# A change to a kernel

A Trainium2 kernel in Tile for eight cores. Each change is traced through the code before it is run; then its result is given, and at the end why.

## The inputs

From the reference program:

~~~python
D_MODEL = 1024
BATCH = 1
SEQ = 512
DEPTH = 1
CHUNK = 64
HEAD_DIM = 64
N_HEADS_A = 8
N_HEADS_B = 8
WIDTH_A = N_HEADS_A * HEAD_DIM
WIDTH_B = N_HEADS_B * HEAD_DIM
Q_BLOCK = 128
LEFT_CHUNKS = 8
BAND_CHUNKS = LEFT_CHUNKS + 1
BAND = BAND_CHUNKS * CHUNK
REL_CLIP = 128
N_REL = 2 * REL_CLIP + 1
D_FF = 2816
EPS = 1e-6
N_MOD = 9
FORGET_BIAS_CENTER = 3.0
NEG_INF = -1e30
IN_SIZES = (WIDTH_A, WIDTH_A, WIDTH_A, N_HEADS_A, WIDTH_B, WIDTH_B, WIDTH_B, D_MODEL, D_MODEL)
IN_COLS = sum(IN_SIZES)
kernel_name = "hybrid_fox_chunkrel_macaron_block"
_drawn_inputs = setup_float32
def setup_float32(seed: int = 0) -> dict:
    key = jax.random.key(0)
    ks = jax.random.split(key, 24)
    nrm = lambda k, shape, s: jax.random.normal(k, shape, jnp.float32) * s
    L, D = DEPTH, D_MODEL
    return {
        "x": nrm(ks[0], (BATCH, SEQ, D), 1.0),
        "c": nrm(ks[1], (BATCH, D), 1.0),
        "ada_w": nrm(ks[2], (L, D, N_MOD * D), 0.5 * D ** -0.5),
        "ada_b": nrm(ks[3], (L, N_MOD * D), 0.02),
        "norm_ffn1": 1.0 + nrm(ks[4], (L, D), 0.05),
        "ffn1_w_gate": nrm(ks[5], (L, D, D_FF), D ** -0.5),
        "ffn1_w_up": nrm(ks[6], (L, D, D_FF), D ** -0.5),
        "ffn1_w_down": nrm(ks[7], (L, D_FF, D), D_FF ** -0.5),
        "norm_mix": 1.0 + nrm(ks[8], (L, D), 0.05),
        "mix_w_in": nrm(ks[9], (L, D, IN_COLS), D ** -0.5),
        "forget_b": FORGET_BIAS_CENTER + nrm(ks[10], (L, N_HEADS_A), 0.1),
        "branch_gate_b": nrm(ks[11], (L, 2 * D), 0.02),
        "rel_bias": nrm(ks[12], (L, N_HEADS_B, N_REL), 0.5),
        "branch_w_a": nrm(ks[13], (L, WIDTH_A, D), WIDTH_A ** -0.5),
        "branch_w_b": nrm(ks[14], (L, WIDTH_B, D), WIDTH_B ** -0.5),
        "mix_w_out": nrm(ks[15], (L, D, D), D ** -0.5),
        "norm_ffn2": 1.0 + nrm(ks[16], (L, D), 0.05),
        "ffn2_w_gate": nrm(ks[17], (L, D, D_FF), D ** -0.5),
        "ffn2_w_up": nrm(ks[18], (L, D, D_FF), D ** -0.5),
        "ffn2_w_down": nrm(ks[19], (L, D_FF, D), D_FF ** -0.5),
        "final_norm": 1.0 + nrm(ks[20], (D,), 0.05),
    }
def setup_float32(seed=0):
    import zlib
    import numpy as np
    out = dict(_drawn_inputs(seed))
    spreads = {}
    factors = {'ada_b': 4.029,
     'norm_ffn1': 7.643,
     'norm_mix': 8.0,
     'forget_b': 64.0,
     'branch_gate_b': 50.826,
     'rel_bias': 5.314,
     'norm_ffn2': 7.763}
    for name, (base, spread) in spreads.items():
        noise = np.random.default_rng([zlib.crc32(name.encode()), seed]).standard_normal(out[name].shape)
        drawn = base * np.exp(spread * noise) if base else spread * noise
        out[name] = __import__('jax').numpy.asarray(drawn.astype(out[name].dtype))
    for name, factor in factors.items():
        out[name] = (out[name] * factor).astype(out[name].dtype)
    return out
def setup_inputs():
    return {k: jnp.asarray(v).astype(jnp.bfloat16) for k, v in setup_float32(0).items()}
~~~

## The kernel

This version passes the check below. Parts that the changes do not touch are left out, as marked.

~~~python
from concourse import mybir, bass
BF = mybir.dt.bfloat16
FH = mybir.dt.float16
F32 = mybir.dt.float32
I32 = mybir.dt.int32
AF = mybir.ActivationFunctionType
ALU = mybir.AluOpType
AX = mybir.AxisListType
G8 = [list(range(8))]
CORES = ("core_a", "core_b", "hbm")
NEG = -1.0e30
EPS = 1e-6
def input_shard_spec():
    return {
        "c": (None, CORES),
        "ada_w": (None, CORES, None),
        "ffn1_w_gate": (None, None, CORES),
        "ffn1_w_up": (None, None, CORES),
        "ffn1_w_down": (None, CORES, None),
        "ffn2_w_gate": (None, None, CORES),
        "ffn2_w_up": (None, None, CORES),
        "ffn2_w_down": (None, CORES, None),
# ... lines 23 to 28 left out
def kernel(tc, ins, outs):
    nc = tc.nc
    V, S, T, P, SP = nc.vector, nc.scalar, nc.tensor, nc.gpsimd, nc.sync
    x = ins["x"][0]
    out = outs[0][0]
    from contextlib import ExitStack
    es = ExitStack()
    with es:
        sb = es.enter_context(tc.sbuf_pool(name="sb", bufs=1))
        wk = es.enter_context(tc.sbuf_pool(name="wk", bufs=3))
        pa = es.enter_context(tc.psum_pool(name="pa", bufs=6))
        pm = es.enter_context(tc.psum_pool(name="pm", bufs=2))
        def A(name, shape, dt=BF, tag=None):
            return sb.tile(shape, dt, name=name, tag=tag or name)
        def psa(shape=(128, 512), dt=F32):
            return pa.tile(list(shape), dt, name="psa", tag="a")
        def psd(shape=(128, 2, 256), dt=F32):
            return pa.tile(list(shape), dt, name="psd", tag="a")
        def psm(shape=(128, 512), dt=F32):
            return pm.tile(list(shape), dt, name="psm", tag="m")
        def sync_on(d, on):
            if on is not None:
                tc.add_manual_dep(d.ins, on.ins.name, mybir.DependencyInfo(mybir.DependencyClass.Sync, mybir.DependencyReason.DATA), reason="load window")
            return d
        def ld(dst, src, on=None):
            return sync_on(SP.dma_start(out=dst, in_=src), on)
        c_raw = A("c_raw", [128, 1])
        adaw = A("adaw", [128, 9216], tag="big0")
        vec = A("vec", [96, 128])
        vecg = A("vecg", [2, 128])
        xn = [A("xn0", [128, 2, 1024], tag="xn0")]
        w1 = A("w1", [128, 2 * 2816 + 3072], tag="big1")
        wg1 = w1[:, 0:2816].rearrange("p (t n) -> p t n", t=8)
        wu1 = w1[:, 2816:5632].rearrange("p (t n) -> p t n", t=8)
        wd1 = w1[:, 5632:8704].rearrange("p (t n) -> p t n", t=3)
        wg2, wu2 = A("wg2", [128, 8, 352]), A("wu2", [128, 8, 352])
        wd2 = A("wd2", [128, 3, 1024])
        xo = A("xo", [32, 2, 1024])
        fb = A("fb", [128, 1])
        E = A("E", [128, 384])
        wq, wkk, wv, wga, wgb = (A(n, [128, 8, w]) for n, w in (("wq", 128), ("wkk", 128), ("wv", 128), ("wga", 128), ("wgb", 128)))
        wf = A("wf", [128, 8, 32])
        wbr = A("wbr", [128, 8, 128])
        wo = A("wo", [128, 1024])
        TT = A("TT", [128, 256])
        dscr = nc.dram_tensor("toep", [128 * 384], BF)
        xr = x.rearrange("(t p) n -> p t n", p=128)
        win = ins["mix_w_in"][0].rearrange("(t p) n -> p t n", p=128)
        bgr = ins["branch_gate_b"][0]
        def kn(name):
            return ins[name][0].rearrange("(t p) n -> p t n", p=128)
        ones = A("ones", [128, 128])
        V.memset(ones[:], 1.0)
# ... lines 82 to 86 left out
        MA = A("MA", [128, 128])
        P.affine_select(out=MA[:], in_=zero[:, 0:128], pattern=[[-1, 128]], compare_op=ALU.is_ge, fill=NEG, base=0, channel_multiplier=1)
        MAT = A("MAT", [128, 128])
# ... lines 90 to 108 left out
        def rsqrt_act(dst, ss, shape):
            v = wk.tile(shape, F32, name="rsl")
            S.activation(v[:], ss, AF.Ln, scale=1.0 / 1024.0, bias=epsc[:])
            S.activation(dst, v[:], AF.Exp, scale=-0.5)
        def rsqrt(dst, ss, shape):
            v = wk.tile(shape, F32, name="rsv")
            t = wk.tile(shape, F32, name="rst")
            V.tensor_scalar(v[:], ss, 1.0 / 1024.0, EPS, op0=ALU.mult, op1=ALU.add)
            V.tensor_scalar(dst.bitcast(I32), v[:].bitcast(I32), -0.5, 1597463007.0, op0=ALU.mult, op1=ALU.add)
            for _ in range(2):
                V.tensor_tensor(t[:], dst, dst, op=ALU.mult)
                V.scalar_tensor_tensor(t[:], t[:], -0.5, v[:], op0=ALU.mult, op1=ALU.mult)
                V.scalar_tensor_tensor(dst, t[:], 1.5, dst, op0=ALU.add, op1=ALU.mult)
        def sends(stream, *parts):
            sins = [p[2] for p in parts if p[0] == "rs"]
            with tc.collective(replica_groups=G8, shared_outs=[p[1] for p in parts], shared_ins=sins, sems=len(parts), stream=stream) as cc:
                for (kind, dst, src), sem in zip(parts, cc.sems):
                    if kind == "ag":
                        inc = cc.remote_dma_broadcast_einops(dst, src, remote_sem=sem, repeat="R p f -> S p R f")
                    elif kind == "a2a":
                        inc = cc.remote_dma_broadcast_einops(dst, src, remote_sem=sem, rearrange="R p S f -> S p R f")
                    else:
                        inc = cc.remote_dma_broadcast_einops(dst, src, remote_sem=sem, reduce="R p S f -> S p f", op=ALU.add)
                    cc.wait_inc(sem, inc, acquire=[dst], acquire_for_writing=[src] if kind == "rs" else [])
        def allgather(dst, src, stream):
            sends(stream, ("ag", dst, src))
        def warm(n, cols=512):
            if n <= 0:
                return
            pw = psd((128, 512))
            for i in range(n):
                T.matmul(pw[:, 0:cols], lhsT=ones[:], rhs=zero[:, 0:cols], start=True, stop=True)
        def bc_d(ap):
            return ap.unsqueeze(2).to_broadcast([128, ap.shape[1], 32])
        def bc_c(ap):
            return ap.unsqueeze(1).to_broadcast([128, 4, 32])
# ... lines 145 to 148 left out
        gate = [A(f"gate{i}", [128, 8], F32) for i in range(3)]
        gbias = A("gbias", [128, 2], F32)
        def sh(i):
            return mod[:, 24 * i:24 * i + 8]
        class Mods:
            def __init__(self, j0, j1):
                self.j0, self.j1, self.n = j0, j1, (j1 - j0) * 8
            def send(self):
                n, j0 = self.n, self.j0
                pmod = psm((128, 64))
                for i in range(n):
                    col = j0 * 8 + i
                    T.matmul(pmod[:, i:i + 1], lhsT=adaw[:, col * 128:(col + 1) * 128], rhs=cact[:], start=True, stop=True)
                mp = A(f"mp{j0}", [128, n], F32)
                self.ev = V.tensor_copy(mp[:], pmod[:, 0:n])
                self.mall = A(f"mall{j0}", [128, 8, n], F32)
                allgather(self.mall[:], mp[:], "m")
                return self.ev
            def recv0(self):
                self.ms = ms = A(f"ms{self.j0}", [128, self.n], F32)
                V.tensor_reduce(ms[:], self.mall[:].rearrange("p r j -> p j r"), axis=AX.X, op=ALU.add)
            def recv(self):
                j0, j1 = self.j0, self.j1
                if not hasattr(self, "ms"):
                    self.recv0()
                ms = self.ms
                return V.tensor_tensor(mod[:, j0 * 8:j1 * 8], ms[:], vecT[:, j0 * 8:j1 * 8], op=ALU.add)
        def make_gs(i):
            V.scalar_tensor_tensor(gs[i][:], mod[:, 24 * i + 8:24 * i + 16], 1.0, vecT[:, 72 + 8 * i:80 + 8 * i], op0=ALU.add, op1=ALU.mult)
        def make_gate(i):
            V.tensor_scalar(gate[i][:], mod[:, 24 * i + 16:24 * i + 24], 0.5, None, op0=ALU.mult)
# ... lines 180 to 182 left out
        h1 = A("h1", [128, 8, 256], FH)
        junk = A("junk", [128, 1024], tag="pT00")
        junk2 = A("junk2", [128, 1024], tag="pT01")
        def xsq(hh):
            t0, t1 = 2 * hh, 2 * hh + 1
            S.activation(junk[:], xn[hh][:, 0, :], AF.Square, accum_out=ssx[:, t0:t0 + 1])
            V.scalar_tensor_tensor(junk2[:], xn[hh][:, 1, :], 1.0, xn[hh][:, 1, :], op0=ALU.mult, op1=ALU.mult, accum_out=ssx[:, t1:t1 + 1])
        def xnorm(hh, f):
            t0 = 2 * hh
            f(rx[:, t0:t0 + 2], ssx[:, t0:t0 + 2], [128, 2])
            for t in (t0, t0 + 1):
                V.tensor_scalar(dg[:, t, :], ident[:], rx[:, t:t + 1], None, op0=ALU.mult)
        class MakeH1:
            def __init__(self, hh):
                self.hh = hh
            def mm(self):
                hh = self.hh
                self.pt = [psa((128, 2, 256)) for _ in range(4)]
                for d2 in range(4):
                    for k in range(2):
                        dt = 2 * d2 + k
                        for j in range(2):
                            T.matmul(self.pt[d2][:, k, j * 128:(j + 1) * 128], lhsT=xn[hh][:, j, dt * 128:(dt + 1) * 128], rhs=dg[:, 2 * hh + j, :], start=True, stop=True)
            def ew(self):
                hh = self.hh
                for d2 in range(4):
                    for k in range(2):
                        dt = 2 * d2 + k
                        dst = h1[:, dt, :]
                        src = self.pt[d2][:, k, :]
                        if d2 % 2 and (hh == 0 or d2 == 1):
                            V.tensor_scalar(dst, src, gs[0][:, dt:dt + 1], sh(0)[:, dt:dt + 1], op0=ALU.mult, op1=ALU.add)
                        else:
                            S.activation(dst, src, AF.Identity, scale=gs[0][:, dt:dt + 1], bias=sh(0)[:, dt:dt + 1])
        xres = [[A(f"xres{h}{i}", [128, 4, 32], F32) for i in range(2)] for h in range(2)]
        def load_res():
            for h in range(2):
                po = psm((128, 8, 32), BF)
                for dt in range(8):
                    T.transpose(po[:, dt, :], xo[:, h, dt * 128:(dt + 1) * 128], ident[0:32, 0:32])
                for i in range(2):
                    S.activation(xres[h][i][:], po[:, 4 * i:4 * i + 4, :], AF.Copy)
        class OwnNorm:
            def stat(self):
                self.ss = A("oss", [32, 1], F32)
                self.rs = A("ors", [32, 1], F32)
                V.scalar_tensor_tensor(junk2[0:32, :], xo[:, 1, :], 1.0, xo[:, 1, :], op0=ALU.mult, op1=ALU.mult, accum_out=self.ss[:])
                rsqrt(self.rs[:], self.ss[:], [32, 1])
                self.dg = A("odg", [32, 32], FH)
                V.tensor_scalar(self.dg[:], ident[0:32, 0:32], self.rs[:], None, op0=ALU.mult)
            def mm(self):
                self.p = psm((128, 8, 32))
                for dt in range(8):
                    T.matmul(self.p[:, dt, :], lhsT=xo[:, 1, dt * 128:(dt + 1) * 128], rhs=self.dg[:], start=True, stop=True)
            def gather(self):
                t = A("ott", [128, 8, 32], F32, tag="ht")
                V.tensor_tensor(t[:], self.p[:], bc_d(gs[0][:]), op=ALU.mult)
                hs = A("ohs", [128, 8, 32], FH)
                r = V.tensor_tensor(hs[:], t[:], bc_d(sh(0)), op=ALU.add)
                self.hT = hT = A("h1B", [128, 8, 256], FH)
                allgather(hT[:], hs[:].rearrange("p t c -> p (t c)"), "s1")
                return r
        SZ = [128, 128, 96]
        SEQ = [[0, 1, 2, 3], [4, 5, 6, 7]]
        PAR = [[0, 2, 4, 6], [1, 3, 5, 7]]
        def ybufs(n, tag):
            return [[A(f"y{n}{h}{i}", [128, 8, 4, 32], FH, tag=f"y{tag}{h}{i}") for i in range(2)] for h in range(2)]
        ybuf1, ybuf2, ybuf3 = ybufs(1, 1), ybufs(2, 2), ybufs(3, 1)
        class Ffn:
            def __init__(self, rhs, wg, wu, wd, gt, ybuf, nm, parts=SEQ):
                self.parts = parts
                self.rhs, self.w, self.wd, self.gt, self.ybuf = rhs, (wg, wu), wd, gt, ybuf
                self.act = A(f"act{nm}", [128, 3, 256], FH, tag=f"act{nm[1]}")
            def gu_k(self, p, m, ks):
                z = SZ[m]
                for g in range(2):
                    for kt in ks:
                        T.matmul(p[0:z, g, :], lhsT=self.w[g][:, kt, m * 128:m * 128 + z], rhs=self.rhs(kt), start=kt == 0 and g == 0, stop=kt == 7 and g == 1)
            def fin(self, p, m):
                z = SZ[m]
                sg = wk.tile([128, 256], FH, name="sg")
                S.activation(sg[0:z, :], p[0:z, 0, :], AF.Silu)
                return V.tensor_tensor(self.act[0:z, m, :], sg[0:z, :], p[0:z, 1, :], op=ALU.mult)
            def gu_g(self, m, ks=range(8)):
                if ks[0] == 0:
                    self.p = psa((128, 2, 256))
                z = SZ[m]
                for kt in ks:
                    T.matmul(self.p[0:z, 0, :], lhsT=self.w[0][:, kt, m * 128:m * 128 + z], rhs=self.rhs(kt), start=kt == 0, stop=False)
            def gu_u(self, m):
                z = SZ[m]
                for kt in range(8):
                    T.matmul(self.p[0:z, 1, :], lhsT=self.w[1][:, kt, m * 128:m * 128 + z], rhs=self.rhs(kt), start=False, stop=kt == 7)
                self.fin(self.p, m)
            def gu(self, *ms):
                for m in ms:
                    p = psa((128, 2, 256))
                    self.gu_k(p, m, range(8))
                    r = self.fin(p, m)
                return r
            def gu_ksplit(self, hooks):
                ps = [psa((128, 2, 256)) for _ in range(3)]
                for m in range(3):
                    self.gu_k(ps[m], m, range(0, 4))
                hooks[3]()
                for m in range(3):
                    self.gu_k(ps[m], m, range(4, 8))
                    r = self.fin(ps[m], m)
                    if hooks[m]:
                        hooks[m]()
                return r
            def down(self, *qs, hook=None, fine=False):
                last = None
                for q in qs:
                    dts = self.parts[q]
                    if fine:
                        ps = [psa((128, 256)) for _ in range(4)]
                        for i, dt in enumerate(dts):
                            for m in range(3):
                                z = SZ[m]
                                T.matmul(ps[i][:], lhsT=self.wd[0:z, m, dt * 128:(dt + 1) * 128], rhs=self.act[0:z, m, :], start=m == 0, stop=m == 2)
                        for i, dt in enumerate(dts):
                            evict_y(self.ybuf[q], i, ps[i][:], dt, self.gt, i % 2)
                        continue
                    ps = [psd(), psd()]
                    for ms in ((0, 1), (2,)):
                        for i in range(2):
                            for j in range(2):
                                dt = dts[2 * i + j]
                                for m in ms:
                                    z = SZ[m]
                                    T.matmul(ps[i][:, j, :], lhsT=self.wd[0:z, m, dt * 128:(dt + 1) * 128], rhs=self.act[0:z, m, :], start=m == 0 and j == 0, stop=m == 2 and j == 1)
                        if hook:
                            hook()
                            hook = None
                    for i in range(2):
                        for j in range(2):
                            last = evict_y(self.ybuf[q], 2 * i + j, ps[i][:, j, :], dts[2 * i + j], self.gt, i)
                return last
        def evict_y(yb, k, src, dt, gt, dve):
            src = src.rearrange("p (s c) -> p s c", c=32)
            if dve:
                return V.tensor_scalar(yb[:, :, k, :], src, gt[:, dt:dt + 1], None, op0=ALU.mult)
            return S.activation(yb[:, :, k, :], src, AF.Copy, scale=gt[:, dt:dt + 1])
        class Chain:
            def __init__(self, h, ybuf, xin, nm, gsc, shf):
                self.h, self.ybuf, self.xin, self.nm, self.gsc, self.shf = h, ybuf, xin, nm, gsc, shf
            def src(self):
                return [self.ybuf[i][:].rearrange("p s t c -> p s (t c)") for i in range(2)]
            def send_rs(self):
                self.r = [A(f"r{self.nm}{i}", [128, 4, 32], FH) for i in range(2)]
                sends(f"s{self.h}", *[("rs", self.r[i][:].rearrange("p t c -> p (t c)"), y) for i, y in enumerate(self.src())])
            def send(self):
                self.r8 = [A(f"r8{self.nm}{i}", [128, 8, 128], FH, tag=f"r8{self.h}{i}") for i in range(2)]
                sends(f"s{self.h}", *[("a2a", self.r8[i][:], y) for i, y in enumerate(self.src())])
            def sum(self, *ii):
                nm = self.nm
                if not hasattr(self, "x1"):
                    self.x1 = [A(f"x1{nm}{i}", [128, 4, 32], F32) for i in range(2)]
                    self.sq = [A(f"sq{nm}{i}", [128, 4, 32], tag=f"sq{i}") for i in range(2)]
                for i in ii or range(2):
                    ps = psm((128, 4, 32))
                    for r in range(8):
                        T.matmul(ps[:].rearrange("p t c -> p (t c)"), lhsT=identh[:], rhs=self.r8[i][:, r, :], start=r == 0, stop=r == 7)
                    V.tensor_tensor(self.x1[i][:], self.xin[i][:], ps[:], op=ALU.add)
                    S.activation(self.sq[i][:], self.x1[i][:], AF.Square)
            def pgs(self):
                nm = self.nm
                self.pg_ = [A(f"pg{nm}{i}", [128, 4, 32], F32, tag=f"pg{i}") for i in range(2)]
                for i in range(2):
                    V.tensor_tensor(self.pg_[i][:], self.x1[i][:], bc_d(self.gsc[:, 4 * i:4 * i + 4]), op=ALU.mult)
            def stats(self):
                self.pss = psm((128, 32))
                for dt in range(8):
                    T.matmul(self.pss[:], lhsT=ones[:], rhs=self.sq[dt // 4][:, dt % 4, :], start=dt == 0, stop=dt == 7)
            def norm_rs(self, f):
                if not hasattr(self, "pg_"):
                    self.pgs()
                self.rs_ = rs = A(f"rs{self.nm}", [128, 32], F32, tag="rs")
                f(rs[:], self.pss[:], [128, 32])
            def norm(self, f=None):
                nm = self.nm
                if f is not None:
                    self.norm_rs(f)
                self.hs = [A(f"hs{nm}{i}", [128, 4, 32], FH) for i in range(2)]
                for i in range(2):
                    ht_ = A(f"ht{nm}{i}", [128, 4, 32], F32, tag=f"ht{i}")
                    V.tensor_tensor(ht_[:], self.pg_[i][:], bc_c(self.rs_[:]), op=ALU.mult)
                    r = V.tensor_tensor(self.hs[i][:], ht_[:], bc_d(self.shf[:, 4 * i:4 * i + 4]), op=ALU.add)
                return r
            def gather(self, *more):
                hT = [A(f"hT{self.nm}{i}", [128, 8, 128], FH) for i in range(2)]
                sends(f"s{self.h}", *[("ag", hT[i][:], self.hs[i][:].rearrange("p t c -> p (t c)")) for i in range(2)], *more)
                return hT
        def rhs_of(hT):
            if isinstance(hT, list):
                return lambda kt: hT[kt // 4][:, :, (kt % 4) * 32:(kt % 4) * 32 + 32]
            return lambda kt: hT[:, :, kt * 32:(kt + 1) * 32]
        T0 = A("T0", [128, 2, 128])
        T2 = A("T2", [128, 128])
        def toeplitz():
            pt0 = psm((128, 2, 128), BF)
            for j in range(2):
                T.transpose(pt0[:, j, :], TT[:, j * 128:(j + 1) * 128], ident[:])
            V.tensor_copy(T0[:], pt0[:])
            V.tensor_copy(T2[:], E[:, 256:384])
        qT = A("qT", [128, 512], FH)
        kT = A("kT", [128, 512], FH)
        nF = A("nF", [128, 4], F32)
        nlf = A("nlf", [128, 4], F32)
        FRh = [A(f"FRh{h}", [6, 128]) for h in range(2)]
        at = [A(f"at{h}", [128, 8, 256], FH) for h in range(2)]
        oS = [A(f"oS{h}", [128, 256], FH) for h in range(2)]
        tg = [A(f"tg{h}", [128, 2, 256], FH) for h in range(2)]
        h2, h3 = [None, None, None], [None, None]
        HP = (slice(0, 64), slice(64, 128))
        class Mix:
            def __init__(self, h):
                self.h = h
                self.cs = slice(256 * h, 256 * h + 256)
            def forget_mm(self):
                rhs = rhs_of(h2[self.h])
                pf = psm((128, 256))
                for kt in range(8):
                    g = 32 * (kt % 4)
                    T.matmul(pf[g:g + 32, :], lhsT=wf[:, kt, :], rhs=rhs(kt), start=kt < 4, stop=kt >= 4)
                self.pfs = A(f"pfs{self.h}", [128, 256], F32, tag="pfs")
                return V.tensor_copy(self.pfs[:], pf[:])
            def forget_t(self):
                self.pf = psm((128, 2))
                for j in range(2):
                    T.matmul(self.pf[:, j:j + 1], lhsT=self.pfs[:, j * 128:(j + 1) * 128], rhs=onesf[:, 0:1], start=True, stop=True)
            def forget_ew(self):
                h = self.h
                fa = A(f"fa{h}", [128, 2], F32)
                V.tensor_scalar(fa[:], self.pf[:], fb[:], None, op0=ALU.add)
                u = A(f"u{h}", [128, 2], F32)
                S.activation(u[:], fa[:], AF.Abs)
                S.activation(u[:], u[:], AF.Exp, scale=-1.0)
                S.activation(u[:], u[:], AF.Ln, bias=1.0)
                V.tensor_scalar(fa[:], fa[:], 0.0, None, op0=ALU.min)
                V.tensor_tensor(nlf[:, 2 * h:2 * h + 2], u[:], fa[:], op=ALU.subtract)
            def forget_sum(self):
                h = self.h
                n0, n1 = nlf[:, 2 * h:2 * h + 1], nlf[:, 2 * h + 1:2 * h + 2]
                pc = psm((128, 2))
                T.matmul(pc[:], lhsT=tri[:], rhs=nlf[:, 2 * h:2 * h + 2], start=True, stop=False)
                if h == 1:
                    T.matmul(pc[:], lhsT=onesf[:], rhs=base[:], start=False, stop=False)
                T.matmul(pc[:, 1:2], lhsT=onesf[:], rhs=n0, start=False, stop=True)
                self.pc = pc
            def forget_hl(self):
# ... lines 435 to 445 left out
            def forget_tr(self):
                pft = psm((6, 128), BF)
                T.transpose(pft[:], self.hl[:].rearrange("p a b -> p (a b)"), ident[:])
                V.tensor_copy(FRh[self.h][:], pft[:])
            def proj(self, w, n=128):
                rhs = rhs_of(h2[self.h])
                p = psa((128, 256))
                for kt in range(8):
                    T.matmul(p[:], lhsT=w[:, kt, 0:128], rhs=rhs(kt), start=kt == 0, stop=kt == 7)
                return p
            def q(self):
                p = self.proj(wq)
                return S.activation(qT[:, self.cs], p[:], AF.Copy, scale=0.125)
            def k(self):
                p = self.proj(wkk)
                return V.tensor_copy(kT[:, self.cs], p[:])
            def v(self, ks=range(8)):
                rhs = rhs_of(h2[self.h])
                if ks[0] == 0:
# ... lines 465 to 470 left out
            def v_tr(self):
                h = self.h
                pvt = psm((128, 2, 2, 64), FH)
                for j in range(2):
                    T.transpose(pvt[:, j].rearrange("p a d -> p (a d)"), self.vT[:, j * 128:(j + 1) * 128], identh[:])
                return V.tensor_copy(va[:, 2 * h:2 * h + 2, :, 0:64], pvt[:])
            def gates_mm(self, *gg, ks=range(8)):
                rhs = rhs_of(h2[self.h])
                if not hasattr(self, "pg"):
# ... lines 480 to 485 left out
            def gates_ew(self):
                for g in range(2):
                    S.activation(tg[self.h][:, g, :], self.pg[g][:], AF.Tanh, scale=0.5, bias=gbias[:, g:g + 1])
            def scores(self, *js):
                for j in js:
                    self.scores_mm(j)
                    self.scores_ew(j)
# ... lines 493 to 511 left out
            def scores_ew(self, *js):
                for j in js:
                    ps = self.sc[j]
                    n = (2 * self.h + j + 1) * 128
                    nm = wk.tile([128, 2], F32, name="nmx")
                    for hd in (1, 0):
                        V.tensor_reduce(nm[:, hd:hd + 1], ps[hd][:, 0:n], axis=AX.X, op=ALU.max, negate=True)
                        S.activation(self.P[j][:, hd, 0:n], ps[hd][:, 0:n], AF.Exp, bias=nm[:, hd:hd + 1])
            def probs_t(self, *js):
                if not hasattr(self, "pt"):
                    self.pt = {}
                for j in js:
                    qt = 2 * self.h + j
                    for hd in (1, 0):
                        self.pt[j, hd] = pt = psa((128, 512), FH)
                        for kt in range(qt + 1):
                            T.transpose(pt[:, kt * 128:(kt + 1) * 128], self.P[j][:, hd, kt * 128:(kt + 1) * 128], identh[:])
            def probs_c(self, *js):
                for j in js:
                    qt = 2 * self.h + j
                    for hd in (1, 0):
                        pt = self.pt[j, hd]
                        dst = self.pT[j][:, hd, 0:qt + 1, :].rearrange("p a b -> p (a b)")
                        if hd:
                            V.tensor_copy(dst, pt[:, 0:(qt + 1) * 128])
                        else:
                            S.activation(dst, pt[:, 0:(qt + 1) * 128], AF.Copy)
# ... lines 539 to 548 left out
            def pv_ew(self):
                self.on = [None, None]
                for j in (1, 0):
                    po = self.po[j]
                    rd = wk.tile([128, 2], F32, name="rd")
                    V.reciprocal(rd[:], po[:, :, 64])
                    on = wk.tile([128, 2, 64], FH, name="on")
                    V.tensor_tensor(on[:], po[:, :, 0:64], rd[:].unsqueeze(2).to_broadcast([128, 2, 64]), op=ALU.mult)
                    self.on[j] = on
            def pv_tr(self):
                h = self.h
                pt = psm((128, 256), FH)
                for j in (1, 0):
                    T.transpose(pt[:, j * 128:(j + 1) * 128], self.on[j][:].rearrange("p a d -> p (a d)"), identh[:])
                V.tensor_copy(oS[h][:], pt[:])
                self.at_send = ("ag", at[h][:], oS[h][:])
            def out_mm(self):
                h = self.h
                self.py = py = [psa((128, 256)), psa((128, 256))]
                for r in range(8):
                    for g in range(2):
                        T.matmul(py[g][:], lhsT=wbr[HP[g], r, :], rhs=at[h][HP[g], r, :], start=r == 0, stop=r == 7)
            def out_ew(self):
                h, py = self.h, self.py
                m0, m1 = wk.tile([128, 256], FH, name="m0"), wk.tile([128, 256], FH, name="m1")
                V.scalar_tensor_tensor(m0[:], tg[h][:, 0, :], 1.0, py[0][:], op0=ALU.add, op1=ALU.mult)
                V.scalar_tensor_tensor(m1[:], tg[h][:, 1, :], 1.0, py[1][:], op0=ALU.add, op1=ALU.mult)
                self.mm = A(f"mm{h}", [128, 256], FH)
                return V.tensor_tensor(self.mm[:], m0[:], m1[:], op=ALU.add)
# ... lines 578 to 586 left out
        class Final:
            def __init__(self, h, ch):
                self.h, self.ch = h, ch
            def split(self):
                h, x1 = self.h, self.ch.xin
                self.xh = A(f"xh{h}", [128, 8, 32], FH)
                self.xl = A(f"xl{h}", [128, 8, 32], FH)
                for i in range(2):
                    V.tensor_copy(self.xh[:, 4 * i:4 * i + 4], x1[i][:])
                    V.tensor_tensor(self.xl[:, 4 * i:4 * i + 4], x1[i][:], self.xh[:, 4 * i:4 * i + 4], op=ALU.subtract)
            def res(self):
                self.ps = [psa((128, 128)) for _ in range(2)]
                for j in range(2):
                    for i, xx in enumerate((self.xh, self.xl)):
                        for g in range(4):
                            T.matmul(self.ps[j][32 * g:32 * g + 32, :], lhsT=xx[:, 2 * g + j, :], rhs=identh[:], start=i == 0, stop=False)
            def sum(self, j):
                ch = self.ch
                rr = [ch.r[j][:].rearrange("p t c -> p (t c)")] if hasattr(ch, "r") else [ch.r8[j][:, r, :] for r in range(8)]
                for r in rr:
                    for g in range(4):
                        T.matmul(self.ps[j][32 * g:32 * g + 32, :], lhsT=r[:, g * 32:g * 32 + 32], rhs=identh[:], start=False, stop=r is rr[-1])
            def norm(self, j):
                h = self.h
                if j == 0:
                    self.pf = [A(f"fpf{i}", [128, 128], F32) for i in range(2)]
                    self.ss = [A(f"fss{h}{i}", [128, 1], F32) for i in range(2)]
                jk = A(f"fjk{j}", [128, 128], F32)
                S.activation(jk[:], self.ps[j][:], AF.Square, accum_out=self.ss[j][:])
                V.tensor_tensor(self.pf[j][:], self.ps[j][:], fnB[:, j, :], op=ALU.mult)
            def norm_mm(self):
                h, ss = self.h, self.ss
                pss = psm((128, 1))
                for j in range(2):
                    T.matmul(pss[:], lhsT=B4[:], rhs=ss[j][:], start=j == 0, stop=j == 1)
                self.rs = A(f"frs{h}", [128, 1], F32)
                self.pss = pss
            def finish_rs(self, f):
                f(self.rs[:], self.pss[:], [128, 1])
            def finish(self, on=None):
                h = self.h
                of = A(f"of{h}", [128, 2, 128])
                V.tensor_scalar(of[:, 0, :], self.pf[0][:], self.rs[:], None, op0=ALU.mult)
                S.activation(of[:, 1, :], self.pf[1][:], AF.Copy, scale=self.rs[:])
                og = A(f"og{h}", [128, 8, 256], tag=f"og{h}")
                pp = [slice(0, 128)] if h == 0 else [slice(32 * g, 32 * g + 32) for g in range(4)]
                sends(f"s{h}", *[("ag", og[q], of[q].rearrange("p j f -> p (j f)")) for q in pp])
                self.og = og
            def store(self, on=None):
                h = self.h
                for g in range(4):
                    d = (SP if g % 2 == 0 or h == 0 else S).dma_start(out=out[256 * h:256 * h + 256, 256 * g:256 * g + 256].rearrange("(r p) d -> p r d", p=32), in_=self.og[32 * g:32 * g + 32])
                    sync_on(d, on if g == 0 else None)
        ET = mybir.EngineType
        with tc.manual_schedule(engines={ET.PE, ET.DVE, ET.Activation, ET.SP, ET.Pool}):
            LNEXP, SILU = "natural_log_exp_and_others", "silu_and_others"
            S.dma_start(out=c_raw[:], in_=ins["c"][0].rearrange("(p o) -> p o", o=1))
            S.dma_start(out=vec[0:72, :], in_=ins["ada_b"][0].rearrange("(a b) -> a b", b=128))
            for i, n in enumerate(("norm_ffn1", "norm_mix", "norm_ffn2")):
                S.dma_start(out=vec[72 + 8 * i:80 + 8 * i, :], in_=ins[n][0].rearrange("(a b) -> a b", b=128))
            S.preload_act_table_set(SILU)
            ld(adaw[:, 0:2048], ins["ada_w"][0][:, 0:2048])
            ld(xn[0][:], xr[:, 0:2, :])
            ld(wg1[:, 0:4, :], kn("ffn1_w_gate")[:, 0:4, :])
            ld(wu1[:, 0:4, :], kn("ffn1_w_up")[:, 0:4, :])
            pid = SP.partition_id()
            V.tensor_copy(identh[:], ident[:])
            S.activation(cact[:], c_raw[:], AF.Silu)
            S.preload_act_table_set(LNEXP)
            warm(9)
            M0, M1, M2 = Mods(0, 2), Mods(2, 5), Mods(5, 9)
            e0 = M0.send()
            warm(6)
            for n, w in (("ffn1_w_gate", wg1), ("ffn1_w_up", wu1)):
                ld(w[:, 4:8, :], kn(n)[:, 4:8, :], on=e0 if w is wg1 else None)
            ld(xo[:], x.rearrange("(h q) n -> q h n", h=2)[bass.ds(pid * 32, 32)])
            ld(adaw[:, 2048:5120], ins["ada_w"][0][:, 2048:5120])
            ld(wd1[:, 0:2, :], ins["ffn1_w_down"][0][0:256, :].rearrange("(t p) n -> p t n", p=128))
            ld(wd1[0:96, 2, :], ins["ffn1_w_down"][0][256:352, :])
            ld(E[:, 0:256], ins["rel_bias"][0, 0:1, 1:257].to_broadcast([128, 256]))
            ld(fb[:], ins["forget_b"][0:1, :].to_broadcast([128, 1]))
            ld(vecg[0:1, :], bgr[bass.ds(pid * 128, 128)].unsqueeze(0))
            ld(vecg[1:2, :], bgr[bass.ds(pid * 128 + 1024, 128)].unsqueeze(0))
            for g in range(4):
                ld(fnB[32 * g:32 * g + 32].rearrange("p a b -> p (a b)"), ins["final_norm"][256 * g:256 * g + 256].unsqueeze(0).to_broadcast([32, 256]))
            pv_ = psm((128, 96), BF)
            T.transpose(pv_[:], vec[:], ident[0:96, 0:96])
            xsq(0)
            V.tensor_copy(vecT[:], pv_[:])
            M0.recv0()
            xnorm(0, rsqrt_act)
            M0.recv()
            make_gs(0)
            warm(3)
            H = MakeH1(0)
            H.mm()
            H.ew()
            S.preload_act_table_set(SILU)
            ON = OwnNorm()
            ON.stat()
            F1 = [Ffn(lambda kt: h1[:, kt, :], wg1, wu1, wd1, gate[0], ybuf1[0], "10"), None]
            e1 = []
            F1[0].gu_ksplit([lambda: (M1.send(), ON.mm(), e1.append(ON.gather())), None, lambda: (M1.recv(), make_gate(0), make_gs(1)), load_res])
            h2[2] = ON.hT
            F1[1] = Ffn(rhs_of(h2[2]), wg1, wu1, wd1, gate[0], ybuf1[1], "11")
            F1[0].down(0, 1)
            pg_ = psm((128, 2), BF)
            T.transpose(pg_[:], vecg[:], ident[0:2, 0:2])
            V.tensor_scalar(gbias[:], pg_[:], 0.5, None, op0=ALU.mult)
            ld(wkk[:, :, 0:64], win[:, :, bass.ds(pid * 64 + 512, 64)], on=e1[0])
            ld(wkk[:, :, 64:128], win[:, :, bass.ds(pid * 64 + 2056, 64)])
            ld(wf[:, :, 0:1], win[:, :, bass.ds(pid + 1536, 1)])
            C1 = [Chain(h, ybuf1[h], xres[h], f"1{h}", gs[1][:], sh(1)) for h in range(2)]
            C1[0].send()
            w2 = V.tensor_copy(E[:, 256:384], E[:, 255:256].to_broadcast([128, 128]))
            F1[1].gu(0)
            ld(wq[:, :, 0:64], win[:, :, bass.ds(pid * 64, 64)], on=w2)
            ld(wq[:, :, 64:128], win[:, :, bass.ds(pid * 64 + 1544, 64)])
            ld(dscr.rearrange("(p f) -> p f", p=128), E[:])
            ld(wv[:, :, 0:64], win[:, :, bass.ds(pid * 64 + 1024, 64)])
            ld(wv[:, :, 64:128], win[:, :, bass.ds(pid * 64 + 2568, 64)])
            ld(TT[:], dscr[127:127 + 128 * 383].rearrange("(p f) -> p f", f=383)[:, 0:256])
            ld(adaw[:, 5120:9216], ins["ada_w"][0][:, 5120:9216])
            C1[0].sum()
            C1[0].pgs()
            F1[1].gu_g(1)
            C1[0].stats()
            C1[0].norm_rs(rsqrt)
            F1[1].gu_u(1)
            C1[0].norm()
            h2[0] = C1[0].gather()
            F1[1].gu(2)
            F1[1].down(0)
            F1[1].down(1)
            S.preload_act_table_set(LNEXP)
            C1[1].send()
            M = [Mix(0), Mix(1)]
            M[0].forget_mm()
            V.memset(TT[64:128, 0:64], NEG)
            w3 = M[0].k()
            ld(wga[:], win[:, :, bass.ds(pid * 128 + 3080, 128)], on=w3)
            ld(wgb[:], win[:, :, bass.ds(pid * 128 + 4104, 128)])
            ld(wbr[0:64], ins["branch_w_a"][0].rearrange("(t p) n -> p t n", p=64))
            ld(wbr[64:128], ins["branch_w_b"][0].rearrange("(t p) n -> p t n", p=64))
            ld(wo[:], ins["mix_w_out"][0])
            toeplitz()
            M[0].forget_t()
# ... lines 734 to 737 left out
            M[0].forget_hl()
            M[0].v(ks=range(0, 4))
            C1[1].pgs()
            C1[1].stats()
            C1[1].norm_rs(rsqrt_act)
            M[0].v(ks=range(4, 8))
            M[0].forget_tr()
            C1[1].norm()
            h2[1] = C1[1].gather()
            M[0].scores(1, 0)
            M[0].v_tr()
            M[0].gates_mm(0)
            M[0].probs_t(1, 0)
            M[0].probs_c(1, 0)
            M[0].gates_mm(1)
            M[0].pv_mm(1, 0)
            M[0].pv_ew()
            S.preload_act_table_set(SILU)
            M[0].gates_ew()
            S.preload_act_table_set(LNEXP)
            M[1].forget_mm()
            M2.send()
            M[0].pv_tr()
            sends("s0", M[0].at_send)
            w4 = M[1].k()
            ld(wg2[:], kn("ffn2_w_gate"), on=w4)
            ld(wu2[:], kn("ffn2_w_up"))
            M[1].forget_t()
            M[1].forget_ew()
            M[1].q()
            M2.recv()
            make_gate(1)
            make_gate(2)
            make_gs(2)
            M[0].out_mm()
            M[1].forget_sum()
            M[0].out_ew()
            M[1].forget_hl()
            M[1].v()
            M[0].out_wo()
            C2 = [Chain(h, ybuf2[h], C1[h].x1, f"2{h}", gs[2][:], sh(2)) for h in range(2)]
            C2[0].send()
            M[1].forget_tr()
            M[1].scores(1, 0)
            w5 = M[1].v_tr()
            ld(wd2[:, 0:2, :], ins["ffn2_w_down"][0][0:256, :].rearrange("(t p) n -> p t n", p=128), on=w5)
            ld(wd2[0:96, 2, :], ins["ffn2_w_down"][0][256:352, :])
            C2[0].sum()
            M[1].probs_t(1, 0)
            M[1].probs_c(1)
            C2[0].stats()
            C2[0].norm_rs(rsqrt_act)
            M[1].probs_c(0)
            M[1].gates_mm(0)
            C2[0].norm()
            M[1].pv_mm(1, 0)
            M[1].pv_ew()
            M[1].gates_mm(1)
            S.preload_act_table_set(SILU)
            M[1].pv_tr()
            h3[0] = C2[0].gather(M[1].at_send)
            M[1].gates_ew()
            warm(2)
            F2 = [None, None]
            F2[0] = Ffn(rhs_of(h3[0]), wg2, wu2, wd2, gate[2], ybuf3[0], "20", PAR)
            F2[0].gu(0)
            M[1].out_mm()
            M[1].out_ew()
            F2[0].gu_g(1)
            M[1].out_wo()
            C2[1].send()
            C3 = [None, None]
            FN = [None, None]
            def mkfinal(h):
                C3[h] = Chain(h, ybuf3[h], C2[h].x1, f"3{h}", None, None)
                FN[h] = Final(h, C3[h])
                FN[h].split()
            F2[0].gu_u(1)
            mkfinal(0)
            F2[0].gu(2)
            S.preload_act_table_set(LNEXP)
            C2[1].sum()
            F2[0].down(0, hook=lambda: (C2[1].stats(), C2[1].norm(rsqrt_act)))
            S.preload_act_table_set(SILU)
            h3[1] = C2[1].gather()
            F2[0].down(1)
            C3[0].send_rs()
            FN[0].res()
            warm(2)
            F2[1] = Ffn(rhs_of(h3[1]), wg2, wu2, wd2, gate[2], ybuf3[1], "21", PAR)
            F2[1].gu(0)
            mkfinal(1)
            F2[1].gu(1)
            F2[1].gu_g(2, ks=range(0, 4))
            for j in range(2):
                FN[0].sum(j)
                FN[0].norm(j)
            F2[1].gu_g(2, ks=range(4, 8))
            FN[0].norm_mm()
            FN[0].finish_rs(rsqrt)
            F2[1].gu_u(2)
            FN[0].finish()
            l3 = F2[1].down(0)
            F2[1].down(1, fine=True)
            S.preload_act_table_set(LNEXP)
            C3[1].send()
            FN[0].store(on=l3)
            FN[1].res()
            warm(5)
# ... lines 847 to 855 left out
~~~

## The check

Each version is built for the chip and then run in the instruction-level simulator with its race detector on. The run must end, and the outputs must be finite and agree with the reference within bounds. A version can fail by a data race, a semaphore race, a deadlock, NaN or inf, wrong values, a read of memory that it has not written, or a refusal by the build. The simulator fills memory that was never written with NaN and refuses most reads of bytes that still belong to an earlier tile. Tile gives a tile its slot at its first write; tiles of one tag take their slots in the order in which the code first writes them, while other ready work may be reordered; a deadlock over slots is found when the kernel is built.

## Change 1, to the kernel above

~~~diff
--- before.py
+++ after.py
@@ -58,10 +58,9 @@
         vecg = A("vecg", [2, 128])
         xn = [A("xn0", [128, 2, 1024], tag="xn0")]
         w1 = A("w1", [128, 2 * 2816 + 3072], tag="big1")
-        wg1 = w1[:, 0:2816].rearrange("p (t n) -> p t n", t=8)
-        wu1 = w1[:, 2816:5632].rearrange("p (t n) -> p t n", t=8)
+        wug1 = w1[:, 0:5632].rearrange("p (t g n) -> p t g n", t=8, g=2)
         wd1 = w1[:, 5632:8704].rearrange("p (t n) -> p t n", t=3)
-        wg2, wu2 = A("wg2", [128, 8, 352]), A("wu2", [128, 8, 352])
+        wug2 = A("wug2", [128, 8, 2, 352])
         wd2 = A("wd2", [128, 3, 1024])
         xo = A("xo", [32, 2, 1024])
         fb = A("fb", [128, 1])
@@ -249,39 +248,57 @@
             return [[A(f"y{n}{h}{i}", [128, 8, 4, 32], FH, tag=f"y{tag}{h}{i}") for i in range(2)] for h in range(2)]
         ybuf1, ybuf2, ybuf3 = ybufs(1, 1), ybufs(2, 2), ybufs(3, 1)
         class Ffn:
-            def __init__(self, rhs, wg, wu, wd, gt, ybuf, nm, parts=SEQ):
+            def __init__(self, rhs, w, wd, gt, ybuf, nm, parts=SEQ):
                 self.parts = parts
-                self.rhs, self.w, self.wd, self.gt, self.ybuf = rhs, (wg, wu), wd, gt, ybuf
+                self.rhs, self.w, self.wd, self.gt, self.ybuf = rhs, w, wd, gt, ybuf
                 self.act = A(f"act{nm}", [128, 3, 256], FH, tag=f"act{nm[1]}")
+            def mm_a(self, p, m, ks):
+                w = self.w
+                for kt in ks:
+                    if m < 2:
+                        T.matmul(p[:, 0:256], lhsT=w[:, kt, 1, m * 128:m * 128 + 128], rhs=self.rhs(kt), start=kt == 0, stop=False)
+                    else:
+                        T.matmul(p[:, 0:256], lhsT=w[:, kt, :, 256:320], rhs=self.rhs(kt), start=kt == 0, stop=False)
+            def mm_b(self, p, m, ks):
+                w = self.w
+                for kt in ks:
+                    if m < 2:
+                        T.matmul(p[:, 256:512], lhsT=w[:, kt, 0, m * 128:m * 128 + 128], rhs=self.rhs(kt), start=False, stop=kt == 7)
+                    else:
+                        for hf in range(2):
+                            T.matmul(p[64 * hf:64 * hf + 64, 256:384], lhsT=w[:, kt, :, 320:352], rhs=self.rhs(kt, hf), start=False, stop=kt == 7)
             def gu_k(self, p, m, ks):
-                z = SZ[m]
-                for g in range(2):
-                    for kt in ks:
-                        T.matmul(p[0:z, g, :], lhsT=self.w[g][:, kt, m * 128:m * 128 + z], rhs=self.rhs(kt), start=kt == 0 and g == 0, stop=kt == 7 and g == 1)
+                self.mm_a(p, m, ks)
+                self.mm_b(p, m, ks)
             def fin(self, p, m):
-                z = SZ[m]
                 sg = wk.tile([128, 256], FH, name="sg")
-                S.activation(sg[0:z, :], p[0:z, 0, :], AF.Silu)
-                return V.tensor_tensor(self.act[0:z, m, :], sg[0:z, :], p[0:z, 1, :], op=ALU.mult)
+                if m < 2:
+                    S.activation(sg[:], p[:, 0:256], AF.Silu)
+                    return V.tensor_tensor(self.act[:, m, :], sg[:], p[:, 256:512], op=ALU.mult)
+                S.activation(sg[0:64, :], p[64:128, 0:256], AF.Silu)
+                sh_ = wk.tile([128, 128], FH, name="sgh")
+                for hf in range(2):
+                    S.activation(sh_[64 * hf:64 * hf + 32, :], p[64 * hf + 32:64 * hf + 64, 256:384], AF.Silu)
+                V.tensor_tensor(self.act[0:64, 2, :], sg[0:64, :], p[0:64, 0:256], op=ALU.mult)
+                for hf in range(2):
+                    r = V.tensor_tensor(self.act[64:96, 2, 128 * hf:128 * hf + 128], sh_[64 * hf:64 * hf + 32, :], p[64 * hf:64 * hf + 32, 256:384], op=ALU.mult)
+                return r
             def gu_g(self, m, ks=range(8)):
                 if ks[0] == 0:
-                    self.p = psa((128, 2, 256))
-                z = SZ[m]
-                for kt in ks:
-                    T.matmul(self.p[0:z, 0, :], lhsT=self.w[0][:, kt, m * 128:m * 128 + z], rhs=self.rhs(kt), start=kt == 0, stop=False)
-            def gu_u(self, m):
-                z = SZ[m]
-                for kt in range(8):
-                    T.matmul(self.p[0:z, 1, :], lhsT=self.w[1][:, kt, m * 128:m * 128 + z], rhs=self.rhs(kt), start=False, stop=kt == 7)
-                self.fin(self.p, m)
+                    self.p = psa()
+                self.mm_a(self.p, m, ks)
+            def gu_u(self, m, ks=range(8)):
+                self.mm_b(self.p, m, ks)
+                if ks[-1] == 7:
+                    self.fin(self.p, m)
             def gu(self, *ms):
                 for m in ms:
-                    p = psa((128, 2, 256))
+                    p = psa()
                     self.gu_k(p, m, range(8))
                     r = self.fin(p, m)
                 return r
             def gu_ksplit(self, hooks):
-                ps = [psa((128, 2, 256)) for _ in range(3)]
+                ps = [psa() for _ in range(3)]
                 for m in range(3):
                     self.gu_k(ps[m], m, range(0, 4))
                 hooks[3]()
@@ -375,9 +392,12 @@
                 sends(f"s{self.h}", *[("ag", hT[i][:], self.hs[i][:].rearrange("p t c -> p (t c)")) for i in range(2)], *more)
                 return hT
         def rhs_of(hT):
-            if isinstance(hT, list):
-                return lambda kt: hT[kt // 4][:, :, (kt % 4) * 32:(kt % 4) * 32 + 32]
-            return lambda kt: hT[:, :, kt * 32:(kt + 1) * 32]
+            def rhs(kt, hf=None):
+                rr = slice(0, 8) if hf is None else slice(4 * hf, 4 * hf + 4)
+                if isinstance(hT, list):
+                    return hT[kt // 4][:, rr, (kt % 4) * 32:(kt % 4) * 32 + 32]
+                return hT[:, rr, kt * 32:(kt + 1) * 32]
+            return rhs
         T0 = A("T0", [128, 2, 128])
         T2 = A("T2", [128, 128])
         def toeplitz():
@@ -647,8 +667,8 @@
             S.preload_act_table_set(SILU)
             ld(adaw[:, 0:2048], ins["ada_w"][0][:, 0:2048])
             ld(xn[0][:], xr[:, 0:2, :])
-            ld(wg1[:, 0:4, :], kn("ffn1_w_gate")[:, 0:4, :])
-            ld(wu1[:, 0:4, :], kn("ffn1_w_up")[:, 0:4, :])
+            ld(wug1[:, 0:4, 1, :], kn("ffn1_w_gate")[:, 0:4, :])
+            ld(wug1[:, 0:4, 0, :], kn("ffn1_w_up")[:, 0:4, :])
             pid = SP.partition_id()
             V.tensor_copy(identh[:], ident[:])
             S.activation(cact[:], c_raw[:], AF.Silu)
@@ -657,8 +677,8 @@
             M0, M1, M2 = Mods(0, 2), Mods(2, 5), Mods(5, 9)
             e0 = M0.send()
             warm(6)
-            for n, w in (("ffn1_w_gate", wg1), ("ffn1_w_up", wu1)):
-                ld(w[:, 4:8, :], kn(n)[:, 4:8, :], on=e0 if w is wg1 else None)
+            for n, g in (("ffn1_w_gate", 1), ("ffn1_w_up", 0)):
+                ld(wug1[:, 4:8, g, :], kn(n)[:, 4:8, :], on=e0 if g else None)
             ld(xo[:], x.rearrange("(h q) n -> q h n", h=2)[bass.ds(pid * 32, 32)])
             ld(adaw[:, 2048:5120], ins["ada_w"][0][:, 2048:5120])
             ld(wd1[:, 0:2, :], ins["ffn1_w_down"][0][0:256, :].rearrange("(t p) n -> p t n", p=128))
@@ -684,11 +704,11 @@
             S.preload_act_table_set(SILU)
             ON = OwnNorm()
             ON.stat()
-            F1 = [Ffn(lambda kt: h1[:, kt, :], wg1, wu1, wd1, gate[0], ybuf1[0], "10"), None]
+            F1 = [Ffn(lambda kt, hf=None: h1[:, kt, :] if hf is None else h1[:, kt, 128 * hf:128 * hf + 128], wug1, wd1, gate[0], ybuf1[0], "10"), None]
             e1 = []
             F1[0].gu_ksplit([lambda: (M1.send(), ON.mm(), e1.append(ON.gather())), None, lambda: (M1.recv(), make_gate(0), make_gs(1)), load_res])
             h2[2] = ON.hT
-            F1[1] = Ffn(rhs_of(h2[2]), wg1, wu1, wd1, gate[0], ybuf1[1], "11")
+            F1[1] = Ffn(rhs_of(h2[2]), wug1, wd1, gate[0], ybuf1[1], "11")
             F1[0].down(0, 1)
             pg_ = psm((128, 2), BF)
             T.transpose(pg_[:], vecg[:], ident[0:2, 0:2])
@@ -760,8 +780,8 @@
             M[0].pv_tr()
             sends("s0", M[0].at_send)
             w4 = M[1].k()
-            ld(wg2[:], kn("ffn2_w_gate"), on=w4)
-            ld(wu2[:], kn("ffn2_w_up"))
+            ld(wug2[:, :, 1, :], kn("ffn2_w_gate"), on=w4)
+            ld(wug2[:, :, 0, :], kn("ffn2_w_up"))
             M[1].forget_t()
             M[1].forget_ew()
             M[1].q()
@@ -799,7 +819,7 @@
             M[1].gates_ew()
             warm(2)
             F2 = [None, None]
-            F2[0] = Ffn(rhs_of(h3[0]), wg2, wu2, wd2, gate[2], ybuf3[0], "20", PAR)
+            F2[0] = Ffn(rhs_of(h3[0]), wug2, wd2, gate[2], ybuf3[0], "20", PAR)
             F2[0].gu(0)
             M[1].out_mm()
             M[1].out_ew()
@@ -824,7 +844,7 @@
             C3[0].send_rs()
             FN[0].res()
             warm(2)
-            F2[1] = Ffn(rhs_of(h3[1]), wg2, wu2, wd2, gate[2], ybuf3[1], "21", PAR)
+            F2[1] = Ffn(rhs_of(h3[1]), wug2, wd2, gate[2], ybuf3[1], "21", PAR)
             F2[1].gu(0)
             mkfinal(1)
             F2[1].gu(1)
~~~

### Trace

1. The hunks in order.
   - Tiles: `wg1`/`wu1` become one view `wug1` of `w1[:, 0:5632]`, shaped [128, 8, 2, 352]. `wg2`, `wu2` become one tile `wug2`.
   - `Ffn`: it takes one weight `w`. `mm_a`/`mm_b` write PSUM tag "a", and `fin` gains a branch for m = 2 with a new `wk` tile "sgh". `gu_g`, `gu_u`, `gu`, `gu_ksplit` use `psa()` of [128, 512].
   - `rhs_of`: gains `hf`, a half of the eight ranks.
   - Loads of the gate (index 1) and up (index 0) weights go into strided views.
   - The four `Ffn` constructions pass `wug1` or `wug2`.

2. Weight view. 8 · 2 · 352 = 5632, so the rearrange divides exactly, and `wd1` still starts at 5632. `wug2` holds 5632 bf16 = 11264 bytes per partition, the same as the two old tiles of 2816. The growth is "sgh": 128 fp16 = 256 bytes times 3 buffers, 768 bytes. The total cannot be formed from the printed lines, and the growth is small.

3. Who writes the weights? `ld(wug1[:, 0:4, 1, :], ...gate...)` and `ld(wug1[:, 0:4, 0, :], ...up...)` cover t 0 to 3. The loop `for n, g in (("ffn1_w_gate", 1), ("ffn1_w_up", 0))` covers t 4 to 7, with `on=e0 if g else None` on the gate load as before. Source and destination are both [128, 4, 352], in 704-byte runs. The partition is dim 0 and later steps stay inside the row, as the Trainium skill's SBUF page requires. For `wug2`, both halves t 0 to 7 are loaded. Every byte read later is written. If the tracker saw interleaved loads as overlapping, the later load would wait on an earlier one in the same SP program: no cycle.

4. m = 0 and 1. Kt 0 of `mm_a` is `start=True` into `p[:, 0:256]` with gate columns. `mm_b` writes `p[:, 256:512]` with `start=False`. Does its first matmul find clear bits? `psa()` is 512 fp32 = 2 KiB, one bank. By the Trainium skill's PSUM page, the first matmul clears the whole bank on every quadrant it writes, here all four. `mm_b` kt 0 overwrites and kt 1 to 7 add. `fin` then takes Silu of `p[:, 0:256]`, the gate (index 1), times `p[:, 256:512]`, the up (index 0). The roles agree with the old code.

5. m = 2, first part. `lhsT=w[:, kt, :, 256:320]` is [128, 2, 64], 128 stationary columns in the order up 0..63, gate 0..63. So partitions 0..63 of `p[:, 0:256]` hold up for hidden columns 256..319, and partitions 64..127 hold gate. This is a stationary operand with two free dims. Such a pattern is an ordinary step/count list behind dim 0 and one instruction's worth of 128 columns. The skill states no ban on it, and whether the builder accepts it is not printed; the strided moving operand of `rhs_of` shows only the other operand. This stays a small residue for the last step.

6. m = 2, second part. `w[:, kt, :, 320:352]` is [128, 2, 32]: 64 columns, up then gate. For hf = 0 the output is `p[0:64, 256:384]`, for hf = 1 it is `p[64:128, 256:384]`. Both start partitions are legal column tiles (0 and 64). The moving operand is 128 tokens. Trips: kt 0, hf 0 finds bits cleared by `mm_a` kt 0 in quadrants 0 and 1 and overwrites; kt 0, hf 1 does so in quadrants 2 and 3; kt 3 and kt 7 add. The two hf outputs lie in different quadrants, so neither sets the other's bits. Both use all 128 rows, so they are not different row tiles. No conflict.

7. The `stop` flags. Columns 0:256 never receive `stop=True`. The old code likewise closed only with g = 1, and the PSUM page says that flag has no observable effect on hardware. The values do not depend on it.

8. Split runs. In `gu_ksplit`, `gu_k(ps[2], 2, range(0, 4))` runs `mm_a` kt 0..3, then `mm_b` kt 0..3. The second round adds kt 4..7 with `start` false. In `F2[1].gu_g(2, ks=range(0, 4))` `self.p` is allocated, the second call has `ks[0] == 4` and keeps it, and `gu_u(2)` runs all of `mm_b`, then `fin` because `ks[-1]` is 7. The sums are complete in each order.

9. Token order. `rhs_of` for hf = 1 gives ranks 4..7, each 32 columns, which are tokens 128..255 of `rank*32 + c`. The lambda of `F1[0]` gives `h1[:, kt, 128:256]`. Both match `act[64:96, 2, 128 * hf:...]`. With `hf=None` the result is the old slice, so the mixer's calls `rhs(kt)` are unaffected; `gates_mm` is partly left out.

10. `fin` for m = 2. `sg[0:64]` takes Silu of gate rows 64..127. `sh_[0:32]` reads rows 32..63 (gate, hf 0), `sh_[64:96]` reads rows 96..127 (gate, hf 1). The products: `act[0:64]` from `p[0:64, 0:256]` (up 256..319); `act[64:96]`, tokens 0..127, from `p[0:32, 256:384]`; tokens 128..255 from `p[64:96, 256:384]`. Is any read region unwritten? `sh_` rows 32..63 and 96..127 are unwritten and unread; `p[:, 384:512]` likewise. `act[0:96, 2, :]` is whole, and row 64 + i is hidden column 320 + i, which matches `wd[0:96, 2]` loaded from rows 256..351.

11. Are the shifted partitions legal? ScalarE reads start 64, 32, 96 and writes 0, 0, 64. VectorE hf 0 reads start 0 and writes 64. Each span of 32 or 64 rows starts on a quadrant and stays in range. The skill's VectorE page judges an instruction's input and output start quadrants separately. Each multiply has one SBUF and one PSUM input, with equal starts, so its hang condition (two SBUF inputs in different quadrants) and the two-PSUM-input fault do not arise.

12. Can ScalarE and VectorE meet in one bank? V on `p[0:64, 0:256]` needs only `sg`, while S may be reading `p[32:64, 256:384]`: same bank, quadrant 1, and even two reads collide. The framework's bank tracker serialises any same-bank pair of two engines within a tensor, so V waits on the `sh_` activations issued before it. `FN.norm` already has S and V reading `self.ps[j]` with no data edge. Ordered, hence no conflict.

13. Slots and tables. "sgh" has 3 slots and four uses; the fourth first write waits for the first use's multiplies, long issued. All extra Silu calls sit between `preload_act_table_set(SILU)` and the next LNEXP load, `F2[0].gu(2)` and `F2[1].gu_u(2)` included. No printed line still names `wg1`, `wu1`, `wg2` or `wu2`; `down` still uses `SZ`.

14. Weighing. No value, ordering or coverage fault came out of the printed lines. The riskiest new access is V reading `p[0:64, 0:256]` beside S on `p[32:64, 256:384]`; it is closed by the same-bank serialisation. The remaining doubt is the two-dim stationary operand of `lhsT=w[:, kt, :, 256:320]` at the build. The forecast is a pass.

Verdict before the run: it passes the check (chance of passing: 86 in 100).

### Result

The version was refused by the build.

~~~text
AssertionError: matmul: the stationary operand (lhsT) lowers to [[8704, 128], [352, 2], [1, 64]], which must be a [K, M] pattern with exactly one free dimension (got 3 dims including the partition dim); slice or rearrange lhsT so its free dims merge (the compiler back end: "RHS AP can only have one free dimension")
~~~

## Trying a fix

The message refuses a stationary operand with two free dims, `[352, 2]` and `[1, 64]`, behind `[8704, 128]`, the row step of `w1`. It is the change's `lhsT=w[:, kt, :, 256:320]` for m = 2, which step 5 left as a doubt. Up and gate lie 352 elements apart while each supplies 64, so the dims cannot merge. `w[:, kt, :, 320:352]` has the same slip, and both recur with `wug2`. The repair must put the paired columns side by side. Each row of 704 becomes up 0:256, gate 0:256, both 256:320, then both 320:352; the offsets are 0, 256, 512 and 640. Ordering them in the loads keeps the single 128-column matmul, which a split into two matmuls would lose. Every load and slice follows this layout.

~~~diff
--- before.py
+++ after.py
@@ -59,7 +59,7 @@
         xn = [A("xn0", [128, 2, 1024], tag="xn0")]
         w1 = A("w1", [128, 2 * 2816 + 3072], tag="big1")
-        wug1 = w1[:, 0:5632].rearrange("p (t g n) -> p t g n", t=8, g=2)
+        wug1 = w1[:, 0:5632].rearrange("p (t n) -> p t n", t=8)
         wd1 = w1[:, 5632:8704].rearrange("p (t n) -> p t n", t=3)
-        wug2 = A("wug2", [128, 8, 2, 352])
+        wug2 = A("wug2", [128, 8, 704])
         wd2 = A("wd2", [128, 3, 1024])
         xo = A("xo", [32, 2, 1024])
@@ -77,4 +77,7 @@
         def kn(name):
             return ins[name][0].rearrange("(t p) n -> p t n", p=128)
+        def ldw(w, name, g, t0, t1, on=None):
+            for s, d, z in ((0, 256 * g, 256), (256, 512 + 64 * g, 64), (320, 640 + 32 * g, 32)):
+                ld(w[:, t0:t1, d:d + z], kn(name)[:, t0:t1, s:s + z], on=on if s == 0 else None)
         ones = A("ones", [128, 128])
         V.memset(ones[:], 1.0)
@@ -257,15 +260,15 @@
                 for kt in ks:
                     if m < 2:
-                        T.matmul(p[:, 0:256], lhsT=w[:, kt, 1, m * 128:m * 128 + 128], rhs=self.rhs(kt), start=kt == 0, stop=False)
+                        T.matmul(p[:, 0:256], lhsT=w[:, kt, 256 + m * 128:384 + m * 128], rhs=self.rhs(kt), start=kt == 0, stop=False)
                     else:
-                        T.matmul(p[:, 0:256], lhsT=w[:, kt, :, 256:320], rhs=self.rhs(kt), start=kt == 0, stop=False)
+                        T.matmul(p[:, 0:256], lhsT=w[:, kt, 512:640], rhs=self.rhs(kt), start=kt == 0, stop=False)
             def mm_b(self, p, m, ks):
                 w = self.w
                 for kt in ks:
                     if m < 2:
-                        T.matmul(p[:, 256:512], lhsT=w[:, kt, 0, m * 128:m * 128 + 128], rhs=self.rhs(kt), start=False, stop=kt == 7)
+                        T.matmul(p[:, 256:512], lhsT=w[:, kt, m * 128:m * 128 + 128], rhs=self.rhs(kt), start=False, stop=kt == 7)
                     else:
                         for hf in range(2):
-                            T.matmul(p[64 * hf:64 * hf + 64, 256:384], lhsT=w[:, kt, :, 320:352], rhs=self.rhs(kt, hf), start=False, stop=kt == 7)
+                            T.matmul(p[64 * hf:64 * hf + 64, 256:384], lhsT=w[:, kt, 640:704], rhs=self.rhs(kt, hf), start=False, stop=kt == 7)
             def gu_k(self, p, m, ks):
                 self.mm_a(p, m, ks)
@@ -668,6 +671,6 @@
             ld(adaw[:, 0:2048], ins["ada_w"][0][:, 0:2048])
             ld(xn[0][:], xr[:, 0:2, :])
-            ld(wug1[:, 0:4, 1, :], kn("ffn1_w_gate")[:, 0:4, :])
-            ld(wug1[:, 0:4, 0, :], kn("ffn1_w_up")[:, 0:4, :])
+            ldw(wug1, "ffn1_w_gate", 1, 0, 4)
+            ldw(wug1, "ffn1_w_up", 0, 0, 4)
             pid = SP.partition_id()
             V.tensor_copy(identh[:], ident[:])
@@ -679,5 +682,5 @@
             warm(6)
             for n, g in (("ffn1_w_gate", 1), ("ffn1_w_up", 0)):
-                ld(wug1[:, 4:8, g, :], kn(n)[:, 4:8, :], on=e0 if g else None)
+                ldw(wug1, n, g, 4, 8, on=e0 if g else None)
             ld(xo[:], x.rearrange("(h q) n -> q h n", h=2)[bass.ds(pid * 32, 32)])
             ld(adaw[:, 2048:5120], ins["ada_w"][0][:, 2048:5120])
@@ -781,6 +784,6 @@
             sends("s0", M[0].at_send)
             w4 = M[1].k()
-            ld(wug2[:, :, 1, :], kn("ffn2_w_gate"), on=w4)
-            ld(wug2[:, :, 0, :], kn("ffn2_w_up"))
+            ldw(wug2, "ffn2_w_gate", 1, 0, 8, on=w4)
+            ldw(wug2, "ffn2_w_up", 0, 0, 8)
             M[1].forget_t()
             M[1].forget_ew()
~~~

Every stationary slice is now one contiguous run of 128 or 64 elements, and 256 + 256 + 128 + 64 = 704 covers each row once, so the operand check closes and tile sizes stay. PSUM rows keep the order that `fin` reads. Six weight loads become eighteen, each tracked on its own; order on SP keeps the window waits. The main risk is a second fault hidden by the refusal, in the shifted-partition reads of `fin`. A pass is likely. Chance of passing: 84 in 100.

The patched version passed the check.

The pass confirms the merged operand and the reordered loads for both feed-forwards, and clears the forecast's worry about the reads in `fin`; it was not run on a chip. The patch cures the fault for the check and gives up nothing of the change. Its price is three loads for each one, with runs of 256, 64 and 32 elements instead of 352. The slices of both `mm_a` and `mm_b` for m = 2 are mended; no run tested either alone.

## Why change 1 failed

The deciding rule comes from the message: a stationary operand is a [K, M] pattern with exactly one free dimension. Two free dims with counts above 1, as `[352, 2]` and `[1, 64]` here, count as one only if the outer step equals the inner count times the inner step. Before the change, `self.w[g][:, kt, m * 128:m * 128 + z]` took its columns from one weight at a time, so they were always one contiguous run.

On a chip. The build refuses this version, so no program exists and nothing reaches a chip.

The trace in hindsight. Step 5 went wrong. It found the operand to be [128, 2, 64], then called it "an ordinary step/count list behind dim 0" and did not check whether its two free dims merge. The step rightly said that the strided `rhs` shows only the moving operand, but it then did not look at the form of the kernel's other stationary operands. Step 14 named the doubt and still forecast a pass. Step 6 counted the 64 columns of `w[:, kt, :, 320:352]` without asking the same question.

The printed code gave a hint: every stationary slice of the passing kernel whose dims are printed has one free dim, and a transposed input with two free dims is first flattened, as `self.hl` is with `rearrange("p a b -> p (a b)")`. The rule itself is printed only in the message.

The pass of the patched version bears out what steps 6 and 8 to 11 found about the bits, the split runs, the token order and the shifted partitions in `fin`. The coverage in step 3 was recounted for the new columns, as the patch changed the loads.

To carry over. When a change gives `lhsT` a slice with more than one free dim, for example across two weights packed into one tile, write out the step/count list and check that the free dims merge into one: where both counts are above 1, the outer step must equal the inner count times the inner step. The form of the moving operand says nothing about the stationary one.
